# A change to a kernel

A Trainium2 kernel in Tile for eight cores. Each change is traced through the code before it is run; then its result is given, and at the end why.

## The inputs

From the reference program:

~~~python
D_MODEL = 1024
BATCH = 1
SEQ = 128
DEPTH = 1
DEC_BATCH = 1
DEC_SEQ = 1024
PAST_LEN = 128
GRID_W = 64
HEAD_DIM = 64
ATTN_WIDTH = D_MODEL // 2
N_HEADS = ATTN_WIDTH // HEAD_DIM
N_KV_HEADS = max(N_HEADS // 4, 1)
Q_PER_KV = N_HEADS // N_KV_HEADS
KV_WIDTH = N_KV_HEADS * HEAD_DIM
CONV_WIDTH = D_MODEL - ATTN_WIDTH
CONV_K = 3
WINDOW = 128
BLOCK = 128
ROPE_BASE = 10000.0
AXIS_DIM = HEAD_DIM // 2
N_FREQ = AXIS_DIM // 2
N_GROUPS = 4
EXPERTS_PER_GROUP = 8
N_EXPERTS = N_GROUPS * EXPERTS_PER_GROUP
TOP_K = 2
D_EXPERT = D_MODEL // 4
IN_WIDTH = ATTN_WIDTH + 2 * KV_WIDTH + 3 * CONV_WIDTH
EPS = 1e-6
NEG = -1e30
SCALE = HEAD_DIM ** -0.5
kernel_name = "hybrid_swa_shortconv_hmoe_diffusion_step"
_drawn_inputs = setup_float32
def setup_float32(seed: int = 0) -> dict:
    key = jax.random.key(0)
    ks = jax.random.split(key, 32)
    f32 = jnp.float32
    def nrm(k, shape, scale):
        return jax.random.normal(k, shape, f32) * scale
    L, D = DEPTH, D_MODEL
    return {
        "x_prompt": nrm(ks[0], (BATCH, SEQ, D), 1.0),
        "x_sample": nrm(ks[1], (DEC_BATCH, DEC_SEQ, D), 1.0),
        "cache_k": nrm(ks[2], (DEC_BATCH, DEPTH, PAST_LEN, N_KV_HEADS, HEAD_DIM), 1.0),
        "cache_v": nrm(ks[3], (DEC_BATCH, DEPTH, PAST_LEN, N_KV_HEADS, HEAD_DIM), 1.0),
        "c": nrm(ks[4], (DEC_BATCH, D), 1.0),
        "c_ctx": nrm(ks[5], (D,), 1.0),
        "w_mod": nrm(ks[6], (L, D, 6 * D), 0.5 * D ** -0.5),
        "b_mod": nrm(ks[7], (L, 6 * D), 0.02),
        "norm1_g": 1.0 + nrm(ks[8], (L, D), 0.02),
        "w_in": nrm(ks[9], (L, D, IN_WIDTH), D ** -0.5),
        "conv_w": nrm(ks[10], (L, CONV_K, CONV_WIDTH), CONV_K ** -0.5),
        "conv_b": nrm(ks[11], (L, CONV_WIDTH), 0.02),
        "sink": nrm(ks[12], (L, N_HEADS), 0.5),
        "attn_out_g": 1.0 + nrm(ks[13], (L, ATTN_WIDTH), 0.02),
        "conv_out_g": 1.0 + nrm(ks[14], (L, CONV_WIDTH), 0.02),
        "w_o": nrm(ks[15], (L, ATTN_WIDTH + CONV_WIDTH, D), (ATTN_WIDTH + CONV_WIDTH) ** -0.5),
        "norm2_g": 1.0 + nrm(ks[16], (L, D), 0.02),
        "w_coarse": nrm(ks[17], (L, D, N_GROUPS), D ** -0.5),
        "b_coarse": nrm(ks[18], (L, N_GROUPS), 0.01),
        "w_fine": nrm(ks[19], (L, D, N_EXPERTS), D ** -0.5),
        "b_fine": nrm(ks[20], (L, N_EXPERTS), 0.01),
        "w_gate": nrm(ks[21], (L, N_EXPERTS, D, D_EXPERT), D ** -0.5),
        "w_up": nrm(ks[22], (L, N_EXPERTS, D, D_EXPERT), D ** -0.5),
        "w_down": nrm(ks[23], (L, N_EXPERTS, D_EXPERT, D), D_EXPERT ** -0.5),
        "final_g": 1.0 + nrm(ks[24], (D,), 0.02),
    }
def setup_float32(seed=0):
    import zlib
    import numpy as np
    out = dict(_drawn_inputs(seed))
    spreads = {}
    factors = {'norm1_g': 3.063,
     'conv_b': 8.0,
     'sink': 64.0,
     'attn_out_g': 8.0,
     'conv_out_g': 5.815,
     'norm2_g': 3.738,
     'b_coarse': 6.193,
     'b_fine': 8.0,
     'final_g': 8.106,
     'cache_k': 8.0,
     'cache_v': 8.0}
    for name, (base, spread) in spreads.items():
        noise = np.random.default_rng([zlib.crc32(name.encode()), seed]).standard_normal(out[name].shape)
        drawn = base * np.exp(spread * noise) if base else spread * noise
        out[name] = __import__('jax').numpy.asarray(drawn.astype(out[name].dtype))
    for name, factor in factors.items():
        out[name] = (out[name] * factor).astype(out[name].dtype)
    return out
def setup_inputs():
    return {k: jnp.asarray(v).astype(jnp.bfloat16) for k, v in setup_float32(0).items()}
~~~

## The kernel

This version passes the check below. Parts that the changes do not touch are left out, as marked.

~~~python
from contextlib import ExitStack
import numpy as np
import ml_dtypes
import concourse.bass as bass
from concourse import mybir
BF = mybir.dt.bfloat16
F32 = mybir.dt.float32
ALU = mybir.AluOpType
ACT = mybir.ActivationFunctionType
AXX = mybir.AxisListType.X
AX = ("core_a", "core_b", "hbm")
RG = [list(range(8))]
D = 1024
SCALE = 64 ** -0.5
NEG = -1e30
EPS = 1e-6
W = 28
LNEXP = "natural_log_exp_and_others"
def input_shard_spec():
    return {}
def _consts():
    c = {}
    bf = ml_dtypes.bfloat16
    c["ident"] = np.eye(128, dtype=np.float32)
    c["identb"] = np.eye(128).astype(bf)
    inv = (10000.0 ** (-np.arange(16, dtype=np.float32) / 16)).astype(np.float32)
    t = np.arange(1024)
    ang = np.zeros((64, 1024), np.float32)
    rows = (t // 64).astype(np.float32)
    cols = (t % 64).astype(np.float32)
    for d in range(64):
        f = inv[d % 16]
        ang[d] = (rows if d < 32 else cols) * f
    C = np.cos(ang).astype(np.float32)
    S = np.sin(ang).astype(np.float32)
    for d in range(64):
        if (d % 32) < 16:
            S[d] = -S[d]
    C = np.concatenate([C, C], 0).reshape(128, 8, 128)
    S = np.concatenate([S, S], 0).reshape(128, 8, 128)
    c["rope"] = np.stack([C, S], 2).transpose(1, 0, 2, 3).reshape(8 * 128, 256).copy()
    mq = np.zeros((8, 128, 512), np.float32)
    q = np.arange(128)[:, None]
    j = np.arange(128)[None, :]
    for b in range(8):
        mq[b, :, 0:128] = np.where((j <= q) if b < 7 else False, 0, NEG)
        mq[b, :, 128:256] = np.where((j >= q) if b > 0 else False, 0, NEG)
    mt = np.stack([mq[:, :, 0:128].transpose(0, 2, 1), mq[:, :, 128:256].transpose(0, 2, 1)], 2)
    c["maskq"] = mq.reshape(8 * 128, 512).astype(bf)
    c["maskt"] = mt.reshape(8 * 128, 256).astype(bf)
    em = np.ones((8, 148), np.float32)
    em[0, 0] = 0
    em[7, 129] = 0
    em[0, 130] = 0
    em[7, 147] = 0
    c["edge"] = np.repeat(em[:, None, :], 128, 1).reshape(8 * 128, 148).copy()
    oh = np.zeros((128, 8), np.float32)
    for p in range(128):
        oh[p, p // 16] = 1
    c["hsel"] = oh
    sel = np.zeros((32, 32, 128), np.float32)
    for e in range(32):
        sel[e, e, :] = 1
    c["gsel"] = sel.reshape(32, 32 * 128).astype(bf)
    c["utri"] = np.triu(np.ones((72, 72)), 1).astype(bf)
    cs = np.zeros((2, 144), np.float32)
    cs[0, 0:128] = 1
    cs[1, 128:144] = 1
    c["csel"] = cs.astype(bf)
    c["iw"] = np.repeat(np.arange(1, W + 1)[None, :], 128, 0).astype(bf)
    return c
def kernel(tc, ins, outs):
    nc = tc.nc
    V, A, G, T, SY = nc.vector, nc.scalar, nc.gpsimd, nc.tensor, nc.sync
    cst = {k: nc.inline_tensor(v, name="cst_" + k) for k, v in _consts().items()}
    pid = nc.partition_id()
    with tc.sbuf_pool(name="sb", bufs=1) as sb, ExitStack() as early0, ExitStack() as early, \
            tc.psum_pool(name="ps", bufs=5) as ps, nc.allow_low_precision(reason="hi/lo splits"):
        def bank(dt=F32):
            n = 512 if dt == F32 else 1024
            return ps.tile([128, n], dt, name="bank", tag="bank")
        def cbank(dt=F32):
            n = 512 if dt == F32 else 1024
            return ps.tile([128, n], dt, name="cbank", tag="cv", bufs=3)
        big = early0.enter_context(tc.sbuf_pool(name="big", bufs=1))
        ea = early.enter_context(tc.sbuf_pool(name="ea", bufs=1))
        wk = early.enter_context(tc.sbuf_pool(name="wk", bufs=2))
        def slot(i, name):
            return big.tile([128, 6144], BF, name=name, tag="big%d" % i)
        def cload(name, shape, dt, src=None, eng=SY):
            t_ = (ea if name in ("maskq", "maskt", "edge") else sb).tile(shape, dt, name=name)
            eng.dma_start(out=t_[:], in_=src if src is not None else cst[name][:, :])
            return t_
        def vrows(t_, eng, names):
            r = 0
            for nm, n in names:
                ap = ins[nm]
                while len(ap.shape) > 1:
                    ap = ap[0] if ap.shape[0] == 1 else ap.flatten()
                eng.dma_start(out=t_[r:r + n, :], in_=ap.rearrange("(r p) -> r p", p=128))
                r += n
        A.preload_act_table_set(LNEXP)
        identb = sb.tile([128, 128], BF, name="identb")
        Vc = ea.tile([16, 128], BF, name="Vc")
        vrows(Vc, SY, (("c", 8), ("c_ctx", 8)))
        SY.dma_start(out=identb[:], in_=cst["identb"][:, :])
        wmt = slot(0, "wm")
        wm1 = wmt[:, 0:2048].rearrange("p (k n) -> p k n", k=8)
        wm2 = wmt[:, 2048:6144].rearrange("p (k n) -> p k n", k=8)
        wmsrc = ins["w_mod"][0].rearrange("(k p) n -> p k n", p=128)
        SY.dma_start(out=wm1, in_=wmsrc[:, :, bass.ds(pid * 256, 256)])
        xs, xp = ins["x_sample"][0], ins["x_prompt"][0]
        xt = ea.tile([128, D], BF, name="xt")
        xx = ea.tile([20, D], BF, name="xx")
        SY.dma_start(out=xt[:], in_=xs[bass.ds(pid * 128, 128), :])
        SY.dma_start(out=xx[0:1], in_=xs[bass.ds(((pid + 1) % 8) * 128, 1), :])
        SY.dma_start(out=xx[1:2], in_=xp[bass.ds((pid * 16 + 127) % 128, 1), :])
        SY.dma_start(out=xx[2:18], in_=xp[bass.ds(pid * 16, 16), :])
        SY.dma_start(out=xx[18:19], in_=xp[bass.ds((pid * 16 + 16) % 128, 1), :])
        SY.dma_start(out=xx[19:20], in_=xs[bass.ds(((pid + 7) % 8) * 128 + 127, 1), :])
        ident = cload("ident", [128, 128], F32)
        Vt = ea.tile([96, 128], BF, name="Vt")
        vrows(Vt, SY, (("b_mod", 48), ("norm1_g", 8), ("norm2_g", 8), ("final_g", 8), ("attn_out_g", 4),
                       ("conv_out_g", 4), ("conv_w", 12), ("conv_b", 4)))
        onesb = sb.tile([128, 128], BF, name="onesb")
        V.memset(onesb[:], 1.0)
        onesf = sb.tile([128, 128], F32, name="onesf")
        V.memset(onesf[:], 1.0)
        epsc = sb.tile([128, 1], F32, name="epsc")
        V.memset(epsc[:], EPS)
        negh = sb.tile([128, 8], F32, name="negh")
        V.memset(negh[:], -0.5)
        def rsq(t_):
            G.tensor_tensor(t_[:], t_[:], negh[0:t_.shape[0], 0:t_.shape[1]], ALU.pow)
        def rsqw(out, ss, n):
            A.activation(out, ss, ACT.Ln, bias=epsc[0:out.shape[0], :], scale=1.0 / n)
            A.activation(out, out, ACT.Exp, scale=-0.5)
        vps = bank(BF)
        T.transpose(vps[:, 0:16], Vc[:, :], identb[0:16, 0:16])
        cT = sb.tile([128, 16], F32, name="cT")
        V.tensor_copy(cT[:], vps[:, 0:16])
        th = sb.tile([128, 16], F32, name="th")
        A.activation(th[:], cT[:], ACT.Exp, scale=-1.0)
        V.tensor_scalar(th[:], th[:], 1.0, None, ALU.add)
        V.reciprocal(th[:], th[:])
        sl = sb.tile([128, 16], F32, name="sl")
        V.tensor_tensor(sl[:], th[:], cT[:], ALU.mult)
        slr = sb.tile([128, 8, 4], BF, name="slr")
        slv = sl[:].rearrange("p (c k) -> p k c", c=2)
        V.tensor_copy(slr[:, :, 0:2], slv)
        V.tensor_tensor(slr[:, :, 2:4], slv, slr[:, :, 0:2], ALU.subtract)
        def modpart(name, wm_, nj, dep=None):
            mps = bank()
            for j in range(nj):
                for k in range(8):
                    mm_ = T.matmul(mps[:, 4 * j:4 * j + 4], wm_[:, k, 128 * j:128 * j + 128], slr[:, k, :], start=k == 0, stop=k == 7)
                    if dep is not None:
                        after(mm_, dep)
            mm1 = sb.tile([128, nj, 4], F32, name=name + "a")
            V.tensor_copy(mm1[:], mps[:, 0:4 * nj].rearrange("p (j c) -> p j c", c=4))
            mmy = sb.tile([128, 2 * nj], F32, name=name + "b")
            V.tensor_tensor(mmy[:].rearrange("p (j c) -> p j c", c=2), mm1[:, :, 0:2], mm1[:, :, 2:4], ALU.add)
            return mmy
        mmy = modpart("m1", wm1, 2)
        mal1 = sb.tile([128, 8, 4], F32, name="mal1")
        mal2 = sb.tile([128, 8, 8], F32, name="mal2")
        gate = sb.tile([1, 1], F32, name="gate")
        kd = nc.dram_tensor("kd", [1024, 256], BF)
        vd = nc.dram_tensor("vd", [1024, 260], BF)
        kpa = ea.tile([128, 8, 32], BF, name="kpa")
        vpa = ea.tile([128, 388], BF, name="vpa")
        ccs = ExitStack()
        cc = ccs.enter_context(tc.collective(replica_groups=RG, shared_outs=[mal1[:], mal2[:], kpa[:], vpa[:], kd[:, :], vd[:, :]], sems=6))
        inc = cc.remote_dma_broadcast_einops(mal1[:], mmy[:], remote_sem=cc.sems[0], repeat="R p f -> S p R f")
        gi = G.tensor_copy(gate[:], mmy[0:1, 0:1])
        cc.wait_inc(cc.sems[0], inc, acquire=[mal1[:]])
        def after(ins_, on, sync=False):
            tc.add_manual_dep(ins_.ins, on.ins.name, mybir.DependencyInfo(
                mybir.DependencyClass.Sync if sync else mybir.DependencyClass.NoSync, mybir.DependencyReason.DATA))
            return ins_
        def gated(ins_):
            return after(ins_, gi, True)
        wsrc = ins["w_in"][0].rearrange("(k p) n -> p k n", p=128)
        winA = slot(1, "winA").rearrange("p (k n) -> p k n", k=8)
        winB = slot(2, "winB").rearrange("p (k n) -> p k n", k=8)
        winC = slot(3, "winC").rearrange("p (k n) -> p k n", k=8)
        SY.dma_start(out=winA[:, :, 512:768], in_=wsrc[:, :, 512:768])
        gated(SY.dma_start(out=winA[:, :, 0:512], in_=wsrc[:, :, 0:512]))
        rope = ea.tile([128, 256], F32, name="rope")
        gated(SY.dma_start(out=rope[:], in_=cst["rope"][bass.ds(pid * 128, 128), :]))
        ckt = ea.tile([128, 128], BF, name="ckt")
        cvt = ea.tile([128, 128], BF, name="cvt")
        SY.dma_start(out=ckt[:], in_=ins["cache_k"][0, 0].rearrange("s k d -> s (k d)"))
        SY.dma_start(out=cvt[:], in_=ins["cache_v"][0, 0].rearrange("s k d -> s (k d)"))
        sinkb = sb.tile([128, 8], BF, name="sinkb")
        SY.dma_start(out=sinkb[:], in_=ins["sink"][0:1, :].to_broadcast([128, 8]))
        maskq = cload("maskq", [128, 512], BF, cst["maskq"][bass.ds(pid * 128, 128), :])
        maskt = cload("maskt", [128, 256], BF, cst["maskt"][bass.ds(pid * 128, 128), :])
        for j in range(3):
            gated(SY.dma_start(out=winB[:, :, 256 * j:256 * j + 256], in_=wsrc[:, :, 768 + 512 * j:1024 + 512 * j]))
        gated(SY.dma_start(out=wm2, in_=wmsrc[:, :, bass.ds(pid * 512 + 2048, 512)]))
        edge = cload("edge", [128, 148], F32, cst["edge"][bass.ds(pid * 128, 128), :])
        hsel = cload("hsel", [128, 8], F32)
        utri = sb.tile([72, 72], BF, name="utri")
        SY.dma_start(out=utri[:], in_=cst["utri"][:, :])
        csel = sb.tile([2, 144], BF, name="csel")
        SY.dma_start(out=csel[:], in_=cst["csel"][:, :])
        iw = sb.tile([128, W], BF, name="iw")
        SY.dma_start(out=iw[:], in_=cst["iw"][:, :])
        wr = sb.tile([128, 8, 36], BF, name="wr")
        SY.dma_start(out=wr[:, :, 0:4], in_=ins["w_coarse"][0].rearrange("(k p) n -> p k n", p=128))
        SY.dma_start(out=wr[:, :, 4:36], in_=ins["w_fine"][0].rearrange("(k p) n -> p k n", p=128))
        brow = sb.tile([1, 36], BF, name="brow")
        SY.dma_start(out=brow[:, 0:4], in_=ins["b_coarse"][:, :])
        SY.dma_start(out=brow[:, 4:36], in_=ins["b_fine"][:, :])
        wo = sb.tile([128, 8, D], BF, name="wo")
# ... lines 217 to 219 left out
        vT = sb.tile([128, 96], F32, name="vT")
        V.tensor_copy(vT[:], vp2[:, 0:96])
        mod = sb.tile([128, 48, 2], F32, name="mod")
        V.tensor_tensor(mod[:, 0:16], mal1[:].rearrange("p r (j c) -> p (r j) c", c=2),
                        vT[:, 0:16].unsqueeze(2).to_broadcast([128, 16, 2]), ALU.add)
        A1 = sb.tile([128, 8, 2], F32, name="A1")
        V.scalar_tensor_tensor(A1[:], mod[:, 8:16, :], 1.0, vT[:, 48:56].unsqueeze(2).to_broadcast([128, 8, 2]), ALU.add, ALU.mult)
        A2 = sb.tile([128, 8, 2], F32, name="A2")
# ... lines 228 to 233 left out
            def _c(self, r):
                if self.prev is not None:
                    after(r, self.prev)
                self.prev = r
                return r
            def matmul(self, *a_, **k_):
                return self._c(nc.tensor.matmul(*a_, **k_))
            def transpose(self, *a_, **k_):
                return self._c(nc.tensor.transpose(*a_, **k_))
        T = Chain()
        ssq = sb.tile([128, 2], F32, name="ssq")
        V.memset(ssq[:], 1.0)
        junk = wk.tile([128, D], BF, name="junk")
        V.tensor_tensor_reduce(junk[:], xt[:], xt[:], 1.0, 0.0, ALU.mult, ALU.add, ssq[:, 0:1])
        junk = wk.tile([128, D], BF, name="junk")
        A.activation(junk[0:20], xx[:, :], ACT.Square, accum_out=ssq[0:20, 1:2])
        rs1 = sb.tile([128, 2], F32, name="rs1")
        V.tensor_scalar(rs1[:], ssq[:], 1.0 / D, EPS, ALU.mult, ALU.add)
        rsq(rs1)
        dg = ea.tile([128, 2, 2, 128], BF, name="dg")
# ... lines 254 to 257 left out
        hh = ea.tile([128, 8, 148], BF, name="hh")
        hl = ea.tile([128, 8, 148], BF, name="hl")
        xT = sb.tile([128, 8, 144], BF, name="xT")
# ... lines 261 to 264 left out
        for k in range(8):
            pa = pas[k // 3][:, 148 * (k % 3):148 * (k % 3) + 148]
            for l in range(2):
                T.matmul(pa[:, 1:129], xt[:, 128 * k:128 * k + 128], dg[:, 0, l], start=l == 0, stop=l == 1)
            for c0, o0, n in ((0, 129, 19), (19, 0, 1)):
                for l in range(2):
                    T.matmul(pa[:, o0:o0 + n], xx[:, 128 * k:128 * k + 128], dg[0:20, 1, l, c0:c0 + n], start=l == 0, stop=l == 1)
        h32 = ea.tile([128, 8, 148], F32, name="h32")
        for q_ in range(3):
# ... lines 274 to 284 left out
        H = (hh, hl)
# ... lines 286 to 293 left out
        MX = sb.tile([128, 2, 8, 146], BF, name="MX")
        V.memset(MX[:, :, 0:4, 128:130], 0.0)
        SW = [(i + 16) % 32 for i in range(32)]
# ... lines 297 to 300 left out
        kf = ea.tile([128, 144], F32, name="kf")
        kw = ea.tile([128, 128], F32, name="kw")
# ... lines 303 to 308 left out
        K2 = ea.tile([128, 2, 2, 640], BF, name="K2")
        khl = ea.tile([128, 2, 128], BF, name="khl")
        kpl = ea.tile([128, 2, 16], BF, name="kpl")
# ... lines 312 to 315 left out
        V2 = ea.tile([128, 5, 2, 2, 65], BF, name="V2")
        V.memset(V2[:, 3:5], 0.0)
        V.memset(V2[:, 3:5, 0, :, 64:65], 1.0)
        vmy = ea.tile([16, 388], BF, name="vmy")
# ... lines 320 to 335 left out
        A.copy(vmy[:, 260:388], vp[0:16, 0:128])
        incs = [cc.remote_dma_broadcast_einops(kd[:, :], khl[:].rearrange("p l t -> p (l t)"), remote_sem=cc.sems[1], repeat="R t d -> S (R t) d"),
                cc.remote_dma_broadcast_einops(kpa[:], kpl[:].rearrange("p l t -> p (l t)"), remote_sem=cc.sems[2], repeat="R p f -> S p R f"),
                cc.remote_dma_broadcast_einops(vd[:, :], V2[:, 3].rearrange("p l g d -> p (l g d)"), remote_sem=cc.sems[3], repeat="R t d -> S (R t) d"),
                cc.remote_dma_broadcast_einops(vpa[:], vmy[:], remote_sem=cc.sems[4], repeat="R t f -> S (R t) f")]
        gate2 = sb.tile([1, 1], F32, name="gate2")
        gi2 = after(G.tensor_copy(gate2[:], vmy[0:1, 260:261]), cc.last_trigger)
        for i_, ap in enumerate((kd[:, :], kpa[:], vd[:, :], vpa[:])):
            cc.wait_inc(cc.sems[1 + i_], incs[i_], acquire=[ap])
        cps = bank(BF)
        T.transpose(cps[:, 0:128], ckt[:], identb[:])
        for g in range(2):
            for half in range(2):
# ... lines 349 to 352 left out
                for i_, off in enumerate((1, 7)):
                    SY.dma_start(out=dst[:, :, 128 + 128 * i_:256 + 128 * i_],
                                 in_=kd[bass.ds(((pid + off) % 8) * 128 + 64 * g, 64), :].rearrange("p (l t) -> p l t", l=2))
        for i_, off in enumerate((1, 7)):
            lvl = SY.dma_start(out=V2[:, 1 + i_].rearrange("p l g d -> p (l g d)"), in_=vd[bass.ds(((pid + off) % 8) * 128, 128), :])
        after(V.tensor_copy(V2[:, 4, 0, :, 0:64], cvt[:].rearrange("p (g d) -> p g d", g=2)), lkh)
        qr = ea.tile([128, 4, 146], F32, name="qr")
        qw = ea.tile([128, 4, 128], F32, name="qw")
# ... lines 361 to 366 left out
        mmy2 = modpart("m2", wm2, 4)
        inc = cc.remote_dma_broadcast_einops(mal2[:], mmy2[:], remote_sem=cc.sems[5], repeat="R p f -> S p R f")
        gate3 = sb.tile([1, 1], F32, name="gate3")
        gi3 = after(G.tensor_copy(gate3[:], mmy2[0:1, 0:1]), cc.last_trigger)
        for j in range(3):
            after(after(SY.dma_start(out=winC[:, :, 256 * j:256 * j + 256], in_=wsrc[:, :, 1024 + 512 * j:1280 + 512 * j]), gi3, True), lvl)
        for k in (4, 0):
            after(after(SY.dma_start(out=wo[:, k:k + 4], in_=wosrc[:, k:k + 4]), gi3, True), lvl)
        cc.wait_inc(cc.sems[5], inc, acquire=[mal2[:]])
        ccs.close()
        V.tensor_tensor(mod[:, 16:48], mal2[:].rearrange("p r (j c) -> p (r j) c", c=2),
# ... lines 378 to 385 left out
        qhl = ea.tile([128, 2, 4, 146], BF, name="qhl")
        V.tensor_copy(qhl[:, 0], qr[:])
        V.tensor_tensor(qhl[:, 1], qr[:], qhl[:, 0], ALU.subtract)
        QS = ea.tile([128, 8, 128], BF, name="QS")
        QP = ea.tile([128, 8, 16], BF, name="QP")
# ... lines 391 to 396 left out
        sink8 = sb.tile([128, 8], F32, name="sink8")
        after(V.tensor_scalar(sink8[:], sinkb[:], 8.0, None, ALU.mult), lkh)
        def wcv(k, c):
            m, j = c % 4, c // 4
            o = 256 * j + 128 * (m % 2)
            return (winB if m < 2 else winC)[:, k, o:o + 128]
        cn = ea.tile([128, 4, 146], F32, name="cn")
        sq32 = ea.tile([128, 4, 146], F32, name="sq32")
        cps_ = {}
        def conv_mm(m, js):
            if m not in cps_:
                cps_[m] = cbank()
            cp = cps_[m]
            for j in js:
                for k in range(8):
                    for l in range(2):
                        T.matmul(cp[:, 148 * j:148 * j + 148], wcv(k, 4 * j + m),
                                 H[l][:, k, 0:148], start=k + l == 0, stop=k + l == 8)
            if 2 in js:
                conv_ew(m)
        def conv_ew(m):
            cp = cps_[m]
            xm = wk.tile([128, 148], F32, name="xm")
            A.copy(xm[:], cp[:, 296:444])
            u = wk.tile([128, 148], F32, name="u")
# ... lines 422 to 426 left out
            ya, yb, yc = (wk.tile([128, 146], F32, name=n_) for n_ in ("ya", "yb", "yc"))
# ... lines 428 to 434 left out
        a2f = ea.tile([128, 8, 144], F32, name="a2f")
        for c, s, n in ((0, slice(0, 128), 128), (1, slice(128, 144), 16)):
            after(G.tensor_copy(a2f[:, :, s], A2[:, :, c:c + 1].to_broadcast([128, 8, n])), lkh)
        b2h = sb.tile([128, 2, 8, 2], BF, name="b2h")
        V.tensor_copy(b2h[:, 0], B2)
        lb2h = V.tensor_tensor(b2h[:, 1], B2, b2h[:, 0], ALU.subtract)
        rb = sb.tile([72, 2, 36], F32, name="rb")
        b2r = sb.tile([72, 2, D], BF, name="b2r")
# ... lines 443 to 448 left out
        rph = sb.tile([2, 2, 36], BF, name="rph")
        A.copy(rph[:, 0], rp[0:2, 0:36])
        V.tensor_tensor(rph[:, 1], rp[0:2, 0:36], rph[:, 0], ALU.subtract)
        b2t = sb.tile([2, D], BF, name="b2t")
# ... lines 453 to 468 left out
        mxs = sb.tile([128, 8], F32, name="mxs")
        for h in range(8):
# ... lines 471 to 474 left out
            jk = wk.tile([128, 512], BF, name="jk")
            V.tensor_tensor_reduce(jk[:], sp[:], maskq[:], 1.0, -3e38, ALU.add, ALU.max, mxs[:, h:h + 1])
        mb = sb.tile([128, 8], BF, name="mb")
        V.tensor_tensor(mb[:], mxs[:], sink8[:], ALU.max)
        nm = sb.tile([128, 8], F32, name="nm")
        V.tensor_scalar(nm[:], mb[:], -1.0, None, ALU.mult)
        dm = ea.tile([128, 8, 128], BF, name="dm")
# ... lines 482 to 486 left out
        es = sb.tile([128, 8], F32, name="es")
# ... lines 488 to 490 left out
        as2 = sb.tile([128, 2], F32, name="as2")
        attn = ea.tile([128, 8, 64], F32, name="attn")
        den = sb.tile([128, 8], F32, name="den")
        PP = {}
        def pass2(g):
            Ph = wk.tile([128, 4, 512], BF, name="Ph")
            Pl = wk.tile([128, 4, 512], BF, name="Pl")
            for kb in range(4):
# ... lines 499 to 507 left out
                p32 = wk.tile([128, 512], F32, name="p32", bufs=4)
# ... lines 509 to 512 left out
        def pv_g(g):
# ... lines 514 to 525 left out
            jk2 = wk.tile([128, 256], BF, name="jk2")
# ... lines 527 to 534 left out
        vpv = vpa[:, 0:260].rearrange("p (l g d) -> p l g d", l=2, g=2)
        SY.dma_start(out=outs[2].rearrange("a b s k d -> (a b s) (k d)"), in_=vpa[:, 260:388])
        SY.dma_start(out=outs[3].rearrange("a b s k d -> (a b s) k d"), in_=vpv[:, 0, :, 0:64])
        pp = bank()
        for g in range(2):
            for l in range(2):
                T.matmul(pp[64 * g:64 * g + 64, 0:128], QP[:, 4 * g:4 * g + 4].rearrange("p h t -> p (h t)"), K2[:, g, l, 0:128], start=l == 0, stop=l == 1)
        skp = sb.tile([128, 8], F32, name="skp")
        skc = sb.tile([128, 1], F32, name="skc")
        V.tensor_tensor_reduce(skp[:], sink8[:], hsel[:], 1.0, 0.0, ALU.mult, ALU.add, skc[:])
        pm = sb.tile([128, 1], F32, name="pm")
# ... lines 546 to 548 left out
        pP = ea.tile([128, 128], F32, name="pP")
        pden = sb.tile([128, 1], F32, name="pden")
        A.activation(pP[:], pp[:, 0:128], ACT.Exp, scale=SCALE, bias=pm[:], accum_out=pden[:])
        pes = sb.tile([128, 1], F32, name="pes")
# ... lines 553 to 560 left out
        pTh = ea.tile([128, 128], BF, name="pTh")
        pTl = ea.tile([128, 128], BF, name="pTl")
# ... lines 563 to 568 left out
        rc = sb.tile([128, 146], F32, name="rc")
# ... lines 570 to 582 left out
        pa32 = ea.tile([128, 4, 16], F32, name="pa32")
        V.tensor_copy(pa32[:], po[:, 0:64].rearrange("p (m t) -> p m t", t=16))
        psq = ea.tile([128, 4, 16], F32, name="psq")
# ... lines 586 to 590 left out
        pr = sb.tile([128, 16], F32, name="pr")
# ... lines 592 to 597 left out
        def w_o_half(half, ds):
            for d in ds:
                for k in half:
                    for l in range(2):
                        w_o_mm(half, d, k, l)
        def w_o_mm(half, d, k, l):
            T.matmul(wps[d // 3][:, 146 * (d % 3):146 * (d % 3) + 146], wo[:, k, 128 * d:128 * d + 128], MX[:, l, k],
                     start=(k == 4 and l == 0 and d % 3 == 0), stop=(half[0] == 0 and k == 3 and l == 1), skip_group_check=True)
        w_o_half((4, 5, 6, 7), range(0, 4))
        attf = attn[:].rearrange("p h d -> p (h d)")
        ass = sb.tile([128, 1], F32, name="ass")
# ... lines 609 to 620 left out
        x2 = sb.tile([128, 8, 144], F32, name="x2")
        XA = sb.tile([128, 2, 8, 144], BF, name="XA")
        sqb = sb.tile([128, 8, 144], BF, name="sqb")
# ... lines 624 to 628 left out
        xa32 = ea.tile([128, 8, 144], F32, name="xa32")
# ... lines 630 to 646 left out
        T = nc.tensor
# ... lines 648 to 650 left out
        rcv = lt.tile([128, 4, 8, 8 * W], BF, name="rcv")
        yrc = lt.tile([128, 4, 2, D], BF, name="yrc")
        ds_ = lt.tile([128, 8, D], BF, name="ds_")
        dp = lt.tile([128, D], BF, name="dp")
        wgu, wdn = [], []
        for e in range(4):
            t_ = slot(e, "wexp%d" % e)
            gv = t_[:, 0:4096].rearrange("p (k n) -> p k n", k=8)
            dv = t_[:, 4096:6144].rearrange("p (k n) -> p k n", k=2)
            SY.dma_start(out=gv[:, :, 0:256], in_=ins["w_gate"][0, bass.ds(pid * 4 + e, 1)].rearrange("o (k p) n -> p (o k) n", p=128))
            SY.dma_start(out=gv[:, :, 256:512], in_=ins["w_up"][0, bass.ds(pid * 4 + e, 1)].rearrange("o (k p) n -> p (o k) n", p=128))
            SY.dma_start(out=dv, in_=ins["w_down"][0, bass.ds(pid * 4 + e, 1)].rearrange("o (k p) n -> p (o k) n", p=128))
            wgu.append(gv)
            wdn.append(dv)
        rt = lambda n_, sh, dt=F32: sb.tile([72] + sh, dt, name=n_)
# ... lines 666 to 679 left out
        for i in range(2):
            V.scalar_tensor_tensor(fm[:, i].rearrange("p (g e) -> p g e", e=8), gm[:, i].unsqueeze(2).to_broadcast([72, 4, 8]), NEG,
                                   lg[:, i, 4:36].rearrange("p (g e) -> p g e", e=8), ALU.mult, ALU.add)
            V.max(t8[:, i], fm[:, i])
            V.tensor_scalar(mask[:, i], fm[:, i], t8[:, i, 1:2], None, ALU.is_ge)
        rk = bank()
        T.matmul(rk[0:72, 0:32], utri[:], mask[:, 0], start=True, stop=True)
        T.matmul(rk[0:72, 32:64], onesb[0:72, 0:72], mask[:, 0], start=True, stop=False)
        T.matmul(rk[0:72, 32:64], utri[:], mask[:, 1], start=False, stop=True)
        code = rt("code", [2, 32], BF)
        lcode = V.scalar_tensor_tensor(code[:], rk[0:72, 0:64].rearrange("p (i e) -> p i e", i=2), 1.0, mask[:], ALU.add, ALU.mult)
        h2r = lt.tile([72, 2, D], BF, name="h2r")
        for i in range(2):
            A.activation(h2r[:, i], hps[i][0:72, :], ACT.Copy, scale=r2[:, i:i + 1])
            if not i:
                G.tensor_tensor(h2r[:, i], h2r[:, i], b2r[:, i], ALU.add)
            else:
                after(V.tensor_tensor(h2r[:, i], h2r[:, i], b2r[:, i], ALU.add), lcode)
        S = lt.tile([72, 4, 2, 8, W], BF, name="S")
        cview = code[:].rearrange("p i (r e) -> p e i r", e=4)
        for e in range(4):
            cv_ = cview[:, e].unsqueeze(3).to_broadcast([72, 2, 8, W])
            iv_ = iw[0:72, :].unsqueeze(1).unsqueeze(1).to_broadcast([72, 2, 8, W])
            if e < 3:
                li = V.tensor_tensor(S[:, e], cv_, iv_, ALU.is_equal)
                if e == 0:
                    after(li, lcode)
            else:
                sd = lt.tile([72, 2 * 8 * W], F32, name="sd")
                G.tensor_tensor(sd[:].rearrange("p (i r w) -> p i r w", i=2, r=8), cv_, iv_, ALU.subtract)
                A.activation(sd[:], sd[:], ACT.Square)
                lS = A.activation(S[:, e].rearrange("p i r w -> p (i r w)"), sd[:], ACT.Relu, scale=-1.0, bias=onesf[0:72, 0:1])
        cc = early.enter_context(tc.collective(replica_groups=RG, shared_outs=[rcv[:], yrc[:], ds_[:], dp[:]], sems=10))
        for e in range(4):
            snd = wk.tile([128, 8, 8, W], BF, name="snd", bufs=4)
            for kk in range(4):
                xpn = bank()
                for k2 in range(2):
                    k = 2 * kk + k2
                    for i in range(2):
                        T.matmul(xpn[:, 8 * W * k2:8 * W * k2 + 8 * W], h2r[:, i, 128 * k:128 * k + 128],
                                 S[:, e, i].rearrange("p r w -> p (r w)"), start=i == 0, stop=i == 1)
                src = xpn[:, 0:16 * W].rearrange("p (k r w) -> p k r w", k=2, r=8)
                dst = snd[:, :, 2 * kk:2 * kk + 2].rearrange("p r k w -> p k r w")
                if kk % 2 == 0:
                    A.copy(dst, src)
                else:
                    V.tensor_copy(dst, src)
            inc = cc.remote_dma_broadcast_einops(rcv[:, e], snd[:].rearrange("p r k w -> p r (k w)"), remote_sem=cc.sems[e], rearrange="R p S f -> S p R f")
            cc.wait_inc(cc.sems[e], inc, acquire=[rcv[:, e]])
        ltrig = cc.last_trigger
        ce = rt("ce", [2, 4])
        V.tensor_tensor(ce[:], lg[:, :, 0:4], cmb, ALU.subtract)
        A.activation(ce[:], ce[:], ACT.Exp)
        pg = rt("pg", [2])
        V.tensor_reduce(pg[:], ce[:], AXX, ALU.add)
        V.reciprocal(pg[:], pg[:])
        df = rt("df", [2])
        V.tensor_tensor(df[:], t8[:, :, 1], t8[:, :, 0], ALU.subtract)
        ldf = A.activation(df[:], df[:], ACT.Exp)
        p1 = rt("p1", [2])
        V.tensor_scalar(p1[:], df[:], 1.0, None, ALU.add)
        V.reciprocal(p1[:], p1[:])
        V.scalar_tensor_tensor(p1[:], p1[:], 0.5, pg[:], ALU.mult, ALU.mult)
        p2 = rt("p2", [2])
        V.tensor_tensor(p2[:], p1[:], df[:], ALU.mult)
        after(A.preload_act_table_set("exp_and_others"), lS)
        gt = rt("gt", [2, 32])
        g2_ = rt("g2_", [2, 32])
        for i in range(2):
            V.tensor_scalar(gt[:, i], fm[:, i], t8[:, i, 0:1], p1[:, i:i + 1], ALU.is_equal, ALU.mult)
            V.tensor_scalar(g2_[:, i], fm[:, i], t8[:, i, 1:2], p2[:, i:i + 1], ALU.is_equal, ALU.mult)
        V.tensor_tensor(gt[:], gt[:], g2_[:], ALU.add)
        W2 = W // 2
        Sg = lt.tile([72, 4, 2, 2, 8, W2], BF, name="Sg")
        gview = gt[:].rearrange("p i (r e) -> p e i r", e=4)
        CT = lt.tile([128, 4, 2, 144], BF, name="CT")
        for e in range(4):
            cps2 = bank(BF)
            for j in range(2):
                after(G.tensor_tensor(Sg[:, e, j], S[:, e, :, :, W2 * j:W2 * j + W2], gview[:, e].unsqueeze(3).to_broadcast([72, 2, 8, W2]), ALU.mult), ltrig)
                for i in range(2):
                    T.transpose(cps2[0:8 * W2, 144 * j + 72 * i:144 * j + 72 * i + 72], Sg[:, e, j, i].rearrange("p r w -> p (r w)"), identb[0:72, 0:72])
            V.tensor_copy(CT[0:8 * W2, e], cps2[0:8 * W2, 0:288].rearrange("p (j t) -> p j t", j=2))
        ov = rt("ov", [64])
        ovs = rt("ovs", [1], BF)
        V.tensor_scalar(ov[:], code[:].rearrange("p i e -> p (i e)"), float(W), None, ALU.is_gt)
        V.reduce_max(ovs[:], ov[:], AXX)
        ovp = bank()
        T.matmul(ovp[0:1, 0:1], ovs[:], onesb[0:72, 0:1], start=True, stop=True)
        ovi = sb.tile([1, 1], mybir.dt.int32, name="ovi")
        V.tensor_copy(ovi[:], ovp[0:1, 0:1])
        for e in range(4):
            pgt, pup = cbank(), cbank()
            for f in range(4):
                dst = (pgt, pup)[f // 2]
                for k in range(8):
                    T.matmul(dst[:, 8 * W * (f % 2):8 * W * (f % 2) + 8 * W], wgu[e][:, k, 128 * f:128 * f + 128],
                             rcv[:, e, :, W * k:W * k + W], start=k == 0, stop=k == 7)
            tt = wk.tile([128, 16 * W], F32, name="tt")
            A.activation(tt[:], pgt[:, 0:16 * W], ACT.Tanh, scale=0.5)
            V.scalar_tensor_tensor(tt[:], tt[:], 1.0, pgt[:, 0:16 * W], ALU.add, ALU.mult)
            ab = wk.tile([128, 2, 2, 8, W2], BF, name="ab")
            for f in range(2):
                V.tensor_tensor(ab[:, f].rearrange("p j r w -> p r j w"),
                                tt[:, 8 * W * f:8 * W * f + 8 * W].rearrange("p (r j w) -> p r j w", r=8, j=2),
                                pup[:, 8 * W * f:8 * W * f + 8 * W].rearrange("p (r j w) -> p r j w", r=8, j=2), ALU.mult)
            ysn = wk.tile([128, 2, D], BF, name="ysn")
            for j in range(2):
                for hf in range(2):
                    yp = bank()
                    for f in range(2):
                        T.matmul(yp[0:8 * W2, :], ab[:, f, j].rearrange("p r w -> p (r w)"), wdn[e][:, f, 512 * hf:512 * hf + 512], start=f == 0, stop=f == 1)
                    if hf == 0:
                        A.copy(ysn[0:8 * W2, j, 0:512], yp[0:8 * W2, :])
                    else:
                        V.tensor_copy(ysn[0:8 * W2, j, 512:1024], yp[0:8 * W2, :])
            inc = cc.remote_dma_broadcast_einops(yrc[0:8 * W2, e], ysn[0:8 * W2], remote_sem=cc.sems[4 + e], rearrange="R (S w) j d -> S (R w) j d")
            cc.wait_inc(cc.sems[4 + e], inc, acquire=[yrc[0:8 * W2, e]])
        n_over = nc.values_load(ovi[0:1, 0:1], min_val=0, max_val=72)
        with tc.If(n_over > 0):
            gfo = wk.tile([72, 64], F32, name="gfo", bufs=1)
            V.tensor_tensor(gfo[:], gt[:].rearrange("p i e -> p (i e)"), ov[:], ALU.mult)
            gtp = bank()
            h2f = lt.tile([128, 8, 144], BF, name="h2f")
            for i in range(2):
                T.transpose(gtp[0:32, 72 * i:72 * i + 72], gfo[:, 32 * i:32 * i + 32], ident[0:72, 0:72])
                hfp = bank(BF)
                for k in range(8):
                    T.transpose(hfp[:, 72 * k:72 * k + 72], h2r[:, i, 128 * k:128 * k + 128], identb[0:72, 0:72])
                V.tensor_copy(h2f[:, :, 72 * i:72 * i + 72], hfp[:, 0:576].rearrange("p (k t) -> p k t", k=8))
            gT = wk.tile([32, 144], BF, name="gT", bufs=1)
            V.tensor_copy(gT[:], gtp[0:32, 0:144])
            yT = lt.tile([128, 8, 144], F32, name="yT")
            V.memset(yT[:], 0.0)
            with tc.For_i(0, 32) as e:
                wf = slot(0, "wfall")
                wg = wf[:, 0:4096].rearrange("p (k n) -> p k n", k=8)
                wd = wf[:, 4096:6144].rearrange("p (k n) -> p k n", k=2)
                SY.dma_start(out=wg[:, :, 0:256], in_=ins["w_gate"][0, bass.ds(e, 1)].rearrange("o (k p) n -> p (o k) n", p=128))
                SY.dma_start(out=wg[:, :, 256:512], in_=ins["w_up"][0, bass.ds(e, 1)].rearrange("o (k p) n -> p (o k) n", p=128))
                SY.dma_start(out=wd, in_=ins["w_down"][0, bass.ds(e, 1)].rearrange("o (k p) n -> p (o k) n", p=128))
                gs = wk.tile([32, 128], BF, name="gs", bufs=1)
                SY.dma_start(out=gs[:], in_=cst["gsel"][:, bass.ds(e * 128, 128)])
                pgt, pup, pgb = bank(), bank(), bank()
                for f in range(4):
                    dst = (pgt, pup)[f // 2]
                    for k in range(8):
                        T.matmul(dst[:, 144 * (f % 2):144 * (f % 2) + 144], wg[:, k, 128 * f:128 * f + 128], h2f[:, k], start=k == 0, stop=k == 7)
                T.matmul(pgb[:, 0:144], gs[:], gT[:], start=True, stop=True)
                gb = wk.tile([128, 144], F32, name="gb", bufs=1)
                A.copy(gb[:], pgb[:, 0:144])
                t3 = wk.tile([128, 288], F32, name="t3", bufs=1)
                A.activation(t3[:], pgt[:, 0:288], ACT.Tanh, scale=0.5)
                V.scalar_tensor_tensor(t3[:], t3[:], 1.0, pgt[:, 0:288], ALU.add, ALU.mult)
                V.tensor_tensor(t3[:], t3[:], pup[:, 0:288], ALU.mult)
                ab2 = wk.tile([128, 2, 144], BF, name="ab2", bufs=1)
                V.tensor_tensor(ab2[:], t3[:].rearrange("p (f t) -> p f t", f=2), gb[:].unsqueeze(1).to_broadcast([128, 2, 144]), ALU.mult)
                for d0, nd in ((0, 3), (3, 3), (6, 2)):
                    yp = bank()
                    for d in range(nd):
                        for f in range(2):
                            T.matmul(yp[:, 144 * d:144 * d + 144], wd[:, f, 128 * (d0 + d):128 * (d0 + d) + 128], ab2[:, f], start=f == 0, stop=f == 1)
                    yv = yT[:, d0:d0 + nd].rearrange("p d t -> p (d t)")
                    V.tensor_tensor(yv, yv, yp[:, 0:144 * nd], ALU.add)
            for d in range(8):
                for c, s in cls:
                    V.scalar_tensor_tensor(x2[:, d, s], yT[:, d, s], G2[:, d, c:c + 1], x2[:, d, s], ALU.mult, ALU.add)
        yps = [cbank() for _ in range(3)]
        for e in range(4):
            for d in range(8):
                yd = yps[d // 3][:, 144 * (d % 3):144 * (d % 3) + 144]
                for j in range(2):
                    T.matmul(yd, yrc[0:8 * W2, e, j, 128 * d:128 * d + 128], CT[0:8 * W2, e, j],
                             start=(e == 0 and j == 0 and d % 3 == 0), stop=(e == 3 and j == 1), skip_group_check=True)
        zb = lt.tile([128, 8, 144], BF, name="zb")
        sq3 = lt.tile([128, 8, 144], BF, name="sq3")
        fps = bank()
        o1, o2 = bank(BF), bank(BF)
        for d in range(8):
            yd = yps[d // 3][:, 144 * (d % 3):144 * (d % 3) + 144]
            for c, s in cls:
                V.scalar_tensor_tensor(x2[:, d, s], yd[:, s], G2[:, d, c:c + 1], x2[:, d, s], ALU.mult, ALU.add)
            A.activation(sq3[:, d], x2[:, d], ACT.Square)
            V.tensor_scalar(zb[:, d], x2[:, d], fg[:, d:d + 1], None, ALU.mult)
            T.transpose(o1[:, 128 * d:128 * d + 128], zb[:, d, 0:128], identb[:])
            T.transpose(o2[0:16, 128 * d:128 * d + 128], zb[:, d, 128:144], identb[:])
        for d in range(8):
            T.matmul(fps[:, 0:1], sq3[:, d, 0:128], onesb[:, 0:1], start=d == 0, stop=d == 7)
        for d in range(8):
            T.matmul(fps[0:16, 1:2], sq3[:, d, 128:144], onesb[:, 0:1], start=d == 0, stop=d == 7)
        r3_ = sb.tile([128, 2], F32, name="r3_")
        V.memset(r3_[:], 1.0)
        V.tensor_scalar(r3_[:, 0:1], fps[:, 0:1], 1.0 / D, EPS, ALU.mult, ALU.add)
        V.tensor_scalar(r3_[0:16, 1:2], fps[0:16, 1:2], 1.0 / D, EPS, ALU.mult, ALU.add)
        rsq(r3_)
        zs = lt.tile([128, D], BF, name="zs")
        zp = lt.tile([16, D], BF, name="zp")
        V.tensor_scalar(zs[:], o1[:], r3_[:, 0:1], None, ALU.mult)
        A.activation(zp[:], o2[0:16, :], ACT.Copy, scale=r3_[0:16, 1:2])
        inc = cc.remote_dma_broadcast_einops(ds_[:], zs[:], remote_sem=cc.sems[8], repeat="R t d -> S t R d")
        inc2 = cc.remote_dma_broadcast_einops(dp[:], zp[:], remote_sem=cc.sems[9], repeat="R t d -> S (R t) d")
        cc.wait_inc(cc.sems[8], inc, acquire=[ds_[:]])
        cc.wait_inc(cc.sems[9], inc2, acquire=[dp[:]])
        SY.dma_start(out=outs[1].rearrange("a (r t) d -> t (a r) d", t=128), in_=ds_[:])
        SY.dma_start(out=outs[0].rearrange("a s d -> (a s) d"), in_=dp[:])
~~~

## The check

Each version is built for the chip and then run in the instruction-level simulator with its race detector on. The run must end, and the outputs must be finite and agree with the reference within bounds. A version can fail by a data race, a semaphore race, a deadlock, NaN or inf, wrong values, a read of memory that it has not written, or a refusal by the build. The simulator fills memory that was never written with NaN and refuses most reads of bytes that still belong to an earlier tile. Tile gives a tile its slot at its first write; tiles of one tag take their slots in the order in which the code first writes them, while other ready work may be reordered; a deadlock over slots is found when the kernel is built.

## Change 1, to the kernel above

~~~diff
--- before.py
+++ after.py
@@ -3,6 +3,7 @@
 import ml_dtypes
 import concourse.bass as bass
 from concourse import mybir
+from concourse.libnrt import get_dma_mask_from_physical, logical_to_physical_core_id
 BF = mybir.dt.bfloat16
 F32 = mybir.dt.float32
 ALU = mybir.AluOpType
@@ -877,9 +878,19 @@
         zp = lt.tile([16, D], BF, name="zp")
         V.tensor_scalar(zs[:], o1[:], r3_[:, 0:1], None, ALU.mult)
         A.activation(zp[:], o2[0:16, :], ACT.Copy, scale=r3_[0:16, 1:2])
-        inc = cc.remote_dma_broadcast_einops(ds_[:], zs[:], remote_sem=cc.sems[8], repeat="R t d -> S t R d")
-        inc2 = cc.remote_dma_broadcast_einops(dp[:], zp[:], remote_sem=cc.sems[9], repeat="R t d -> S (R t) d")
-        cc.wait_inc(cc.sems[8], inc, acquire=[ds_[:]])
-        cc.wait_inc(cc.sems[9], inc2, acquire=[dp[:]])
-        SY.dma_start(out=outs[1].rearrange("a (r t) d -> t (a r) d", t=128), in_=ds_[:])
-        SY.dma_start(out=outs[0].rearrange("a s d -> (a s) d"), in_=dp[:])
+        for arm in tc.SwitchCoreId([mybir.EngineType.Pool], n=256):
+            me = int(arm) % 128
+            base = arm.logical - arm.logical % 8
+            phys = [logical_to_physical_core_id(base + r, arm.node_id_4) for r in range(8)]
+            masks = [get_dma_mask_from_physical(p, phys[0]) for p in phys]
+            r = phys.index(me)
+            to = dict(pid=phys[0] % 8, routing_id=arm.pa.rid, dma_engine_mask=masks[r])
+            cc.remote_dma(ds_[:, r], zs[:], remote_sem=cc.sems[8], **to)
+            cc.remote_dma(dp[16 * r:16 * r + 16], zp[:], remote_sem=cc.sems[9], **to)
+            if r == 0:
+                total = sum(bin(m).count("1") for m in masks)
+                cc.wait_inc(cc.sems[8], total, acquire=[ds_[:]])
+                cc.wait_inc(cc.sems[9], total, acquire=[dp[:]])
+        with tc.If(pid == 0):
+            SY.dma_start(out=outs[1].rearrange("a (r t) d -> t (a r) d", t=128), in_=ds_[:])
+            SY.dma_start(out=outs[0].rearrange("a s d -> (a s) d"), in_=dp[:])
~~~

### Trace

1. Hunk by hunk.
- Hunk 1 imports `get_dma_mask_from_physical` and `logical_to_physical_core_id`. It touches no buffer.
- Hunk 2 removes two broadcasts, two unconditional `wait_inc` calls and two unconditional stores. It adds a Pool-side `SwitchCoreId` with n=256, two `cc.remote_dma` per arm, waits only where `r == 0`, and a `tc.If(pid == 0)` round the stores to `outs[1]` and `outs[0]`. It touches `ds_`, `dp`, `zs`, `zp`, `cc.sems[8]` and `cc.sems[9]`. No PSUM bank, pool tag or tile size changes.

2. Names. `me`, `base`, `phys`, `masks`, `r` and `to` are Python values. Does any clobber a live name? The earlier `r` in `vrows` is local to that function, and the `rearrange` strings hold their own letters. `base` and `masks` appear nowhere in the printed tail. `mask` is a different name, the routing mask tile. Nothing after the loop reads `r`. `pid` as a keyword inside `dict(pid=phys[0] % 8, ...)` does not rebind the variable `pid`, so `tc.If(pid == 0)` still reads `nc.partition_id()`.

3. Shapes.
- `ds_` is `[128, 8, D]`, so `ds_[:, r]` is `[128, D]`, and `zs` is `[128, D]`.
- `dp` is `[128, D]`, so `dp[16*r:16*r+16]` is `[16, D]`, and `zp` is `[16, D]`.
- By hand: r=0 gives rows 0..15, r=3 gives 48..63, r=7 gives 112..127. The eight ranges tile all 128 partitions.
- For `ds_`, the removed pattern `"R t d -> S t R d"` put sender R at index R of the second axis, which is what `ds_[:, r]` does. For `dp`, `"(R t) d"` is row 16R + t, again the same place.

The start partitions of `dp` are multiples of 16, and these are DMA operands, so no engine-quadrant rule is involved. The placement agrees with the old one.

4. Which core receives? Every arm computes `phys` for the eight logical cores of its own group and sends to `phys[0]`. An arm whose logical id is 13 has base 8 and candidates 8..15. Its index r should be 5, provided that `me` is a physical id in the same numbering as `phys`. If `me` were missing from the list, `phys.index(me)` would raise while the kernel is built. The line `me = int(arm) % 128` with n=256 suggests two variants of each of 128 cores. `arm.pa.rid` and `arm.node_id_4` come from the builder. The Trainium skill does not say how these ids are numbered, so this cannot be closed from the printed lines.

5. Does `r == 0` name the same core as `pid == 0`? `r` is the position within the group of eight. `pid` is the partition id, already used as rank 0..7 in `bass.ds(pid * 128, 128)`. If rank order is logical order, both name the first core. Then the core that waits is the one that stores. The fixed broadcasts use rank order R in the same sense, which is consistent but does not prove the mapping.

6. Semaphore counts. Core r uses the engines of `masks[r]`. Core 0 waits on `total`, the sum of set bits over the eight masks, for semaphore 8 and again for semaphore 9. With two engines per sender, for example, the arrivals would be 2 for each of eight senders, 16 in all, and `total` would be 16.

The suspicion is a wait that is met early. The Trainium skill's DMA page says that a semaphore counts finishing engines and that only the full count means that all data has landed. Eight senders share one semaphore here, so an intermediate count identifies no sender. The wait, however, asks for every increment of every sender, and there is no later DMA on these two semaphores to fill a gap. Under one increment per selected engine, the wait therefore cannot pass early.

If each `remote_dma` instead added 16 whatever its mask, arrivals would total 128 and `total` would be smaller, so core 0 would store early. The mask sum is the only contract that the diff shows.

7. Senders' order. `zs` is written by VectorE through `V.tensor_scalar(zs[:], ...)`, and `zp` by ScalarE. The remote DMAs read them from inside the switch. Tile tracks these reads as accesses within a discrete block and must make Pool wait for both producers. Neither tile is rewritten later, so a late DMA read meets no new writer.

8. Receiver's order. `ds_` and `dp` are named in `shared_outs` of the second collective, and nothing else writes them. The old acquires were unconditional. The new ones sit only in arms with r == 0, issued on Pool. The store on SY sits in a later `tc.If`, which Tile schedules as a unit, with a dependency on the switch block through `ds_` and `dp`. On cores 1..7 the acquire is skipped and the store is skipped too. There is thus no unacquired read on those cores.

Could a peer write before core 0 is ready? The collective opened long before. The earlier exchanges on `cc.sems[0]` to `cc.sems[7]` use the same collective, and all cores have passed its `rcv` waits before they can compute `zs`. Core 0 reads `ds_` only in the final store.

9. Removed waits on cores 1..7. Nothing local consumes semaphores 8 and 9 there, and nobody increments them there either, since every sender aims at `phys[0]`. No leftover count and no unmet wait follow. Core 0's wait depends on the seven other cores reaching their arms, and none of those cores waits on core 0's store, so no cycle appears.

10. The outputs themselves. Before, every core stored `outs[0]` and `outs[1]`. Now only rank 0 does, while `outs[2]` and `outs[3]` are still stored by all cores. On cores 1..7 the first two outputs stay unwritten, which in the simulator means NaN. Whether this fails depends on whether the check compares each core's copy or one copy. "The outputs must be finite" does not settle it. On core 0 both outputs are complete: `outs[1]` covers 8 × 128 rows and `outs[0]` covers 128 rows.

11. Operand legality. The remote DMAs move SBUF to SBUF in bf16 on both sides, with no cast and no PSUM. The destinations keep partitions in dim 0, as the Trainium skill's SBUF page requires. The predicate `pid == 0` must be a runtime value, and `n_over > 0` shows that `tc.If` takes such comparisons. A semaphore wait inside one arm of a Pool-only switch is the builder form most open to refusal, and no printed line settles it.

12. Weighing. Placement, counts, ordering and core selection agree on the printed lines, and no certain fault was found. The riskiest new access is core 0's read of `ds_`, closed by `cc.wait_inc(cc.sems[8], total, acquire=[ds_[:]])`. The leading doubts are the unwritten outputs on cores 1..7, which would show as NaN, followed by a builder refusal over the switch. The forecast is a pass by a narrow margin.

Verdict before the run: it passes the check (chance of passing: 54 in 100).

### Result

The version passed the check.

## Why change 1 passed

A near version read memory that it had not written, or went out of bounds:

~~~text
concourse.bass_interp.WorkerFailure: Worker process crashed during simulation: 2 (exit code 1), 3 (exit code 1), 4 (exit code 1), 5 (exit code 1), 6 (exit code 1), 7 (exit code 1), 8 (exit code 1)
Worker 2 raised RuntimeError: Attempt to read data for sbuf tensor ds__1573 (id: 153) accessed memory that's potentially conflicting with
- qr_512 (line 360, id: 67)
- qw_513 (line 361, id: 68)
- qhl_638 (line 387, id: 72)
- QS_641 (line 390, 
~~~

From that version to this one:

~~~diff
--- before.py
+++ after.py
@@ -892,4 +892,5 @@
                 cc.wait_inc(cc.sems[8], total, acquire=[ds_[:]])
                 cc.wait_inc(cc.sems[9], total, acquire=[dp[:]])
-        SY.dma_start(out=outs[1].rearrange("a (r t) d -> t (a r) d", t=128), in_=ds_[:])
-        SY.dma_start(out=outs[0].rearrange("a s d -> (a s) d"), in_=dp[:])
+        with tc.If(pid == 0):
+            SY.dma_start(out=outs[1].rearrange("a (r t) d -> t (a r) d", t=128), in_=ds_[:])
+            SY.dma_start(out=outs[0].rearrange("a s d -> (a s) d"), in_=dp[:])
~~~

The easiest place to break is the final read of `ds_` on the seven cores that receive nothing. Every arm sends to `phys[0]`, so only that core's `ds_` and `dp` are filled. `with tc.If(pid == 0):` keeps the two stores off the others.

The near version had those stores unconditional and is otherwise the same in the hunk. Its message lists workers 2 to 8, seven of them, without worker 1. Worker 2's read of `ds_` hit bytes still tied to `qr`, `qw`, `qhl` and `QS`. That worker 1 is the receiver is likely; the message does not say it.

The deciding rule comes from the check and the message: most reads of bytes that still belong to an earlier tile are refused, and this read of `ds_` was. In the kernel before the change, the `repeat=` broadcasts pushed `zs` and `zp` to all eight cores, so the unconditional stores were sound there.

On the receiver, `wait_inc` executes nothing. It declares that `total` will arrive, and the reads of `ds_` and `dp` after the join wait for the largest announced count. That orders the stores behind all eight senders.

On a chip. No chip run of this version is shown, and a pass in the simulator leaves that open.

The trace in hindsight. The forecast was right. Step 8 decided it with "the store is skipped too"; the near run, which does not skip it, shows that the skip is needed.

Step 8 is false in "issued on Pool": these two `cc.wait_inc` calls, on `cc.sems[8]` and `cc.sems[9]` without `block_collective=True`, execute nothing, and the later reads of `ds_` and `dp` wait. Its "the acquire is skipped" is also false: after the join the largest count over the arms applies, padded on the other arms. Step 9 is false in "Nothing local consumes semaphores 8 and 9 there, and nobody increments them there either": the join pads the other arms up to the largest count, and every announced count is waited for at the end of the kernel. Step 11 is false in "A semaphore wait inside one arm": the `cc.wait_inc` calls in that arm are declarations only.

The pass settles steps 4 and 6 for the simulator: core numbering and `total` agree. It settles step 10: outputs unwritten on seven cores do not fail the check. Step 4 guessed at unseen builder ids.

To carry over. When a broadcast becomes a send to one core, check that every later read of the destination buffers on the other cores is removed or guarded by that core's id, since their bytes may still belong to earlier tiles.
